# A change to a kernel

A Trainium2 kernel in raw Bass. Each change is traced through the code before it is run; then its result is given, and at the end why.

## The inputs

From the reference program:

~~~python
D_MODEL = 1024
BATCH = 1
SEQ = 512
DEPTH = 1
HEAD_DIM = 64
ROPE_THETA = 10000.0
NORM_EPS = 1e-6
NEG = -1e30
NSA_HEADS = 12
NSA_KV_GROUPS = 3
NSA_HPG = NSA_HEADS // NSA_KV_GROUPS
CMP_BLOCK = 32
CMP_STRIDE = 16
CMP_HIDDEN = 256
SLC_BLOCK = 64
SLC_TOPK = 16
WIN_SIZE = 512
SLC_Q_BLOCK = 64
WIN_Q_BLOCK = 128
DIL_PAIRS = ((128, 1), (512, 4), (2048, 16))
DIL_GROUPS = len(DIL_PAIRS)
DIL_HPG = 4
DIL_HEADS = DIL_GROUPS * DIL_HPG
DIL_NKEYS = max(w // d + 1 for w, d in DIL_PAIRS)
DIL_Q_BLOCK = 128
D_FF = 4 * D_MODEL
Q_A_COLS = NSA_HEADS * HEAD_DIM
KV_A_COLS = NSA_KV_GROUPS * HEAD_DIM
GATE_A_COLS = 3 * NSA_HEADS
QKV_B_COLS = DIL_HEADS * HEAD_DIM
IN_SIZES = (Q_A_COLS, KV_A_COLS, KV_A_COLS, KV_A_COLS, KV_A_COLS, KV_A_COLS, KV_A_COLS,
            GATE_A_COLS, QKV_B_COLS, QKV_B_COLS, QKV_B_COLS, D_MODEL, D_MODEL)
IN_COLS = sum(IN_SIZES)
SPLIT_POINTS = tuple(int(c) for c in np.cumsum(IN_SIZES)[:-1])
DEPTH_2 = 2
DIFF_HEADS = 4
SB_HEADS = 8
def setup_inputs(seed=0):
    out = dict(first_inputs(seed))
    for name, value in second_inputs(seed + 1).items():
        if name != "x":
            out[name + "_2"] = value
    return out
def setup_inputs(seed=0):
    import zlib
    import numpy as np
    out = dict(_drawn_inputs(seed))
    spreads = {}
    factors = {'norm1_g': 8.0,
     'q_norm_a': 8.0,
     'k_norm_cmp': 8.0,
     'k_norm_slc': 8.0,
     'k_norm_win': 8.0,
     'cmp_k_pos': 4.713,
     'q_norm_b': 8.0,
     'k_norm_b': 8.0,
     'norm2_g': 2.931,
     'norm_attn_2': 4.731,
     'b_gate_2': 8.0,
     'diff_lambda_2': 5.814,
     'diff_subln_2': 29.142,
     'norm_ffn_2': 4.293,
     'norm_final_2': 7.961}
    for name, (base, spread) in spreads.items():
        noise = np.random.default_rng([zlib.crc32(name.encode()), seed]).standard_normal(out[name].shape)
        drawn = base * np.exp(spread * noise) if base else spread * noise
        out[name] = __import__('jax').numpy.asarray(drawn.astype(out[name].dtype))
    for name, factor in factors.items():
        out[name] = (out[name] * factor).astype(out[name].dtype)
    return out
~~~

## The kernel

This version passes the check below. Parts that the changes do not touch are left out, as marked.

~~~python
from contextlib import ExitStack
import concourse.bass as bass
from concourse import mybir
F32 = mybir.dt.float32
F32R = mybir.dt.float32r
BF16 = mybir.dt.bfloat16
ALU = mybir.AluOpType
ACT = mybir.ActivationFunctionType
AX_X = mybir.AxisListType.X
P = 128
S = 512
D = 1024
QT = S // P
KT = D // P
HD = 64
HALF = HD // 2
# ... lines 17 to 23 stand in the diff
CMP_N, CMP_PAD, CMP_STRIDE, CMP_LEN = 31, 32, 16, 32
CMP_HID = 256
DIL_GROUPS, DIL_HPG = 3, 4
BLK = 4
RAW_RING, SPLIT_RING = 2, 3
# ... lines 29 to 31 left out
N_MASK = 7
# ... lines 33 to 35 left out
M_ALL = N_MASK * P + QT * CMP_PAD
class Block:
    def __init__(self, pieces, split=True):
        self.pieces, self.split = pieces, split
        self.kts = max(p[5] + p[2] for p in pieces)
        self.width = max(p[6] + p[4] for p in pieces)
class Panel:
    def __init__(self, blocks, width, kts=None, rope=None, turn=False, twice=False, query=False, dest=None, tile0=0,
                 col=0, src=None, up=False, group=0, tiles=0, split_at=None):
        self.blocks, self.width, self.kts = blocks, width, kts
        self.rope, self.turn, self.twice, self.query = rope, turn, twice, query
        self.dest, self.tile0, self.col, self.src = dest, tile0, col, src
# ... lines 48 to 52 left out
        at, ps = 0, []
# ... lines 54 to 58 left out
    return Panel(blocks, at, kts=kts, **what)
def make_plan():
    w = "w_in"
    qa, kc, ks, vs, kw, vw, gn = 0, 768, 1152, 1344, 1536, 1728, 1920
# ... lines 63 to 66 left out
            panel([(w, qa, 512)], rope=G_QA, dest="qa", tile0=0, query=True),
            panel([(w, qa + 512, 256)], rope=G_QA, dest="qa", tile0=4, query=True),
            panel([(w, ks, 192)], rope=G_KS, dest="ks", tile0=0, twice=True),
            panel([(w, kw, 192)], rope=G_KW, dest="kw", tile0=0, twice=True),
# ... lines 71 to 115 left out
    for kind, panels, how in first + layer:
# ... lines 117 to 130 left out
def attention_units(who):
    units, sets = [], 0
    for i in range(QT):
# ... lines 134 to 146 stand in the diff
                for g in range(DIL_GROUPS):
                    for hh in range(2):
                        j0 = max(0, i - 1) if g == 0 else 0
                        off, own = ((BAND, CAUSAL), (MOD4, MOD4C), (MOD16, MOD16C))[g]
                        units.append(dict(i=i, h=g * DIL_HPG + h0 + hh, br=g, set=sets, slot=g * 2 + hh, size=6, vd=HD,
                                          head0=h0, width=(i + 1 - j0) * P, j0=j0, nj=i + 1 - j0,
                                          masks=[((j - j0) * P, own if j == i else off) for j in range(j0, i + 1)]))
                sets += 1
        if who == "diff":
            for h0 in range(0, 4, 2):
                for hh in range(2):
                    for c in range(2):
                        units.append(dict(i=i, h=(h0 + hh) * 2 + c, br=c, set=sets, slot=hh * 2 + c, size=4, vd=P,
                                          head0=h0, width=w, j0=0, nj=i + 1, masks=diag))
                sets += 1
        if who == "stick":
            for h in range(8):
# ... lines 164 to 169 stand in the diff
    stages = first + layer
    blocks, n_split, n_direct = [], 0, 0
    layer_block0 = None
    for n, (kind, panels, how) in enumerate(stages):
# ... lines 174 to 184 left out
        last = n == len(first) - 1 or n == len(stages) - 1 or stages[n + 1][0] == "compress"
# ... lines 186 to 188 left out
    def adds(stage):
        kind, panels, how = stage
# ... lines 191 to 205 left out
        if kind == "attend":
            units, sets = attention_units(how["who"])
            n = len(units)
            a.update(scores=n, probs=n, probs_turned=n, pT_act=n // 2, pT_dve=n // 2, outs=n, combined=sets)
            if how["who"] == "stick":
# ... lines 211 to 216 stand in the diff
                a.update(lam_dots=1, lam_exps=1)
        if kind == "subln":
            a.update(squares=1, mean=1, root=1, roped=1)
# ... lines 220 to 230 left out
        a.update(split_blocks=spl)
# ... lines 232 to 235 left out
    for n, st in enumerate(stages):
# ... lines 237 to 241 left out
    def value(st, name, n, loop):
        v = st[2]["base"].get(name, 0) + n
        return v if loop is None else v + loop * per_layer[name]
    with ExitStack() as ctx:
        def sb(name, shape, dt=F32, scope=ctx):
            return scope.enter_context(nc.sbuf_tensor(name, shape, dt))
# ... lines 248 to 255 left out
        masks = sb("masks", [P, M_ALL], BF16)
        ident_b = sb("ident_b", [P, P], BF16)
        gains = sb("gains", [P, 6, HD])
        gcos, gsin = sb("gcos", [P, QT, HD]), sb("gsin", [P, QT, HD])
        small = sb("small", [P, 192])
# ... lines 261 to 263 left out
        pos_col = sb("pos_col", [P, 2, 16])
        w2_sb = sb("w2_sb", [P, 2, 2, HD])
        lam_in = sb("lam_in", [P, 4 * HD])
        lam_init = sb("lam_init", [P, 2])
# ... lines 268 to 273 stand in the diff
            stage_s, stage_t = sb("stage_s", [P, QT, BANK], F32, r), sb("stage_t", [P, QT, BANK], F32, r)
            stage_u = sb("stage_u", [P, QT, BANK], F32, r)
        with ExitStack() as r:
# ... lines 277 to 287 stand in the diff
            stick_after = sb("stick_after", [P, 2, BANK], F32, r)
        sb("mid_space", [P, 2 * KT * S])
        dest = {}
        with ExitStack() as r:
# ... lines 292 to 298 stand in the diff
                                       sb("hid_h", [P, 2, 192], F32, r2))
                cmp_b = sb("cmp_b", [P, 2, 2], F32, r2)
                kc_n, kc_t = sb("kc_n", [P, HD], F32, r2), sb("kc_t", [P, HD], F32, r2)
                kc_u = sb("kc_u", [P, 2 * HD], F32, r2)
            with ExitStack() as r2:
                y_nsa = sb("y_nsa", [P, QT, 768], F32, r2)
        with ExitStack() as r:
            dest["qb"], dest["kb"] = sb("q_dil", [P, 6, S], F32, r), sb("k_dil", [P, 6, S], F32, r)
            v_dil = sb("v_dil", [P, QT, 768], F32, r)
# ... lines 308 to 320 stand in the diff
        with ExitStack() as r:
            gate_T = sb("gate_T", [P, 16, S], F32, r)
            part_a, part_b = sb("part_a", [P, 2, S], F32, r), sb("part_b", [P, 2, S], F32, r)
# ... lines 324 to 328 left out
        ps = [ctx.enter_context(nc.psum_tensor(f"bank{b}", [P, BANK], F32)) for b in range(8)]
# ... lines 330 to 334 left out
        setup = sem("setup")
# ... lines 336 to 342 stand in the diff
        stored = sem("stored")
        block = ctx.enter_context(nc.Block())
        def staging(st):
            return dict(nsa=(stage_s, stage_t, stage_u), dil=stage_dil, diff=(stage_s, stage_t, stage_u),
# ... lines 347 to 363 left out
        class Splitter:
            def __init__(self, eng, which):
                self.eng, self.which, self.next = eng, which, 0
            def upto(self, st, n, loop):
                while self.next < min(n, st[2]["spl_ahead"]):
# ... lines 369 to 371 left out
                    if self.which == "hi":
                        self.eng.wait_ge(landed[b.raw % RAW_RING], landing(b, loop))
                        if b.spl >= SPLIT_RING:
                            self.eng.wait_ge(products, of_blocks(b.spl - SPLIT_RING + 1, 4, loop))
                        nc.scalar.activation(w_hi[:, slot, 0:n_el], raw[:, b.raw % RAW_RING, 0:n_el],
                                             ACT.Copy).then_inc(w_hi_ready, 1)
                    else:
                        self.eng.wait_ge(w_hi_ready, of_blocks(b.spl + 1, 1, loop))
# ... lines 380 to 396 left out
        def bufs(who):
            return dict(nsa=nsa_bufs, dil=dil_bufs, diff=two_bufs, stick=two_bufs)[who]
# ... lines 399 to 411 stand in the diff
            def loads(bs, loop):
# ... lines 413 to 429 left out
        def _(act):
            spl = Splitter(act, "hi")
            def norm(st, loop):
                for i in range(QT):
                    if i:
                        act.wait_ge(sm["squares"], value(st, "squares", i, loop))
                    nc.scalar.activation(square_junk[:, :], x_sb[:, i, :], ACT.Square,
                                         accum_out=small[:, i:i + 1]).then_inc(sm["squares"], 1)
# ... lines 438 to 444 left out
            def proj(st, loop):
# ... lines 446 to 462 left out
                for k, p in enumerate(panels):
# ... lines 464 to 470 left out
                    for i in range(QT):
# ... lines 472 to 479 left out
                        elif p.twice and not roped:
# ... lines 481 to 483 left out
                            ins = nc.scalar.activation(pair[:, :, 1, :], heads, ACT.Copy)
                        else:
                            to = stage_s if roped else stage_u
                            scale = HD ** -0.5 if p.query and not (roped and p.rope >= 0) else 1.0
                            ins = nc.scalar.activation(to[:, i, 0:p.width], b[:, 0:p.width], ACT.Copy, scale=scale)
                        ins.then_inc(sm["staged"], 1)
# ... lines 490 to 503 left out
            def compress(st, loop):
                for kv in range(2):
# ... lines 506 to 517 stand in the diff
                probs, pT, parts = bufs(who)
# ... lines 519 to 525 stand in the diff
                        src = ps[s % 4][:, 0:W]
                        if s >= 4:
                            act.wait_ge(sm["probs_turned"], value(st, "probs_turned", s - 3, loop))
                        if who == "stick":
                            if s >= 2:
                                act.wait_ge(sm["stick_scan"], value(st, "stick_scan", s - 1, loop))
                            act.wait_ge(sm["scores"], value(st, "scores", s + 1, loop))
# ... lines 533 to 538 stand in the diff
                            act.wait_ge(sm["negmax"], value(st, "negmax", s + 1, loop))
                            nc.scalar.activation(probs[:, s % 4, 0:W], src, ACT.Exp,
# ... lines 541 to 551 stand in the diff
                act.wait_ge(sm["mean"], value(st, "mean", 1, loop))
                nc.scalar.activation(small[:, 16:32], small[:, 16:32], ACT.Sqrt).then_inc(sm["root"], 1)
            def gates(st, loop):
                for k, p in enumerate(st[1]):
                    spl.upto(st, last_block(p) + SPLIT_RING, loop)
                    for q in range(4):
                        act.wait_ge(products, bank_count(p, q, loop))
                        t = 4 * k + q
                        nc.scalar.activation(gate_T[:, t, :], ps[bank_set(k) + q][:, :], ACT.Sigmoid,
                                             bias=bgate[:, t:t + 1] if st[2]["bias"] else 0.0
                                             ).then_inc(sm["gated"], 1)
            def mix(st, loop):
                for k, p in enumerate(st[1]):
                    spl.upto(st, last_block(p) + SPLIT_RING, loop)
                    for q in range(2):
                        t = 2 * k + q
                        act.wait_ge(sm["mixed"], value(st, "mixed", t + 1, loop))
                        nc.scalar.activation(h_hi[:, t, :], part_a[:, t % 2, :],
                                             ACT.Copy).then_inc(sm["split_hi"], 1)
            def add(st, loop):
# ... lines 572 to 627 left out
        def _(pool):
# ... lines 629 to 717 left out
            pool.dma_start(g_final[:, :], A["norm_final_2"].unsqueeze(0).to_broadcast([P, D])).then_inc(consts_in, 16)
        @block.vector
        def _(dve):
# ... lines 721 to 728 left out
            def norm(st, loop):
                dve.wait_ge(sm["squares"], value(st, "squares", QT, loop))
                nc.vector.tensor_scalar(small[:, 4:8], small[:, 0:4], 1.0 / D, EPS, ALU.mult,
                                        ALU.add).then_inc(sm["mean"], 1)
                dve.wait_ge(sm["root"], value(st, "root", 1, loop))
                nc.vector.reciprocal(small[:, 0:4], small[:, 4:8])
                dve.drain()
# ... lines 736 to 738 left out
            def proj(st, loop):
                stage_s, stage_t, stage_u = staging(st)
# ... lines 741 to 746 stand in the diff
                    if p.rope is None:
# ... lines 748 to 755 left out
                    if p.rope != now:
# ... lines 757 to 770 left out
                        dve.drain()
# ... lines 772 to 805 left out
            def compress(st, loop):
# ... lines 807 to 827 left out
                dve.drain()
                nc.vector.tensor_tensor(kc_t[n, :], kc_n[n, :], kc_n[n, :], ALU.mult)
                dve.drain()
                nc.vector.tensor_reduce(small[n, 0:1], kc_t[n, :], AX_X, ALU.add)
                dve.drain()
                nc.vector.tensor_scalar(small[n, 1:2], small[n, 0:1], 1.0 / HD, EPS, ALU.mult,
                                        ALU.add).then_inc(sm["mean"], 1)
                dve.wait_ge(sm["root"], value(st, "root", 1, loop))
                nc.vector.reciprocal(small[n, 2:3], small[n, 1:2])
                dve.drain()
                nc.vector.scalar_tensor_tensor(kc_n[n, :], kc_n[n, :], small[n, 2:3], gains[n, G_KC, :], ALU.mult,
                                               ALU.mult)
                dve.drain()
# ... lines 841 to 843 left out
                dve.drain()
                nc.vector.tensor_tensor(kc_n[n, :], kc_n[n, :], tables[n, C_COSC:C_COSC + HD], ALU.mult)
                dve.drain()
                nc.vector.tensor_tensor(kc_u[n, 0:HD], kc_n[n, :], kc_t[n, :], ALU.add)
                nc.vector.tensor_tensor(kc_u[n, HD:P], kc_n[n, :], kc_t[n, :], ALU.add).then_inc(sm["roped"], 1)
                shut = g_nsa[:, 0, :].rearrange("p (h b) -> p h b", b=3)[:, :, 0]
                nc.vector.tensor_scalar(shut, shut, tables[:, C_VALID:C_VALID + 1], None, ALU.mult)
            def combine(st, loop, who, u, half):
# ... lines 852 to 858 stand in the diff
                    dve.drain()
                    nc.vector.tensor_tensor(small[:, 0:6].rearrange("p (g h) -> p g h", g=3),
                                            small[:, 8:10].unsqueeze(1).to_broadcast([P, 3, 2]),
# ... lines 862 to 878 stand in the diff
                    dve.drain()
                    nc.vector.tensor_reduce(small[:, 30:32], small[:, 24:30].rearrange("p (g h) -> p h g", g=3), AX_X,
                                            ALU.add)
# ... lines 882 to 888 stand in the diff
                    nc.vector.reciprocal(w[:, 0:4], den[:, 0:4])
                    dve.drain()
                    odd = w[:, 1:4:2]
                    nc.vector.tensor_scalar(odd, odd, sub_col[:, 2:3], None, ALU.mult)
                dve.drain()
                cols = n * u["vd"]
                nc.vector.tensor_tensor(parts[:, 0:cols].rearrange("p (n d) -> p n d", n=n),
                                        bank[:, 0:cols].rearrange("p (n d) -> p n d", n=n),
                                        w[:, 0:n].unsqueeze(2).to_broadcast([P, n, u["vd"]]),
                                        ALU.mult).then_inc(sm["combined"], 1)
                dve.drain()
                if who == "diff":
                    pr = parts[:, 0:512].rearrange("p (h c d) -> p h c d", h=2, c=2)
# ... lines 902 to 908 stand in the diff
            def attend(st, loop):
# ... lines 910 to 918 stand in the diff
                    nc.vector.tensor_tensor(prod, lam[:, :, 0, :], lam[:, :, 1, :], ALU.mult)
                    dve.drain()
                    nc.vector.tensor_reduce(small[:, 0:2], prod, AX_X, ALU.add).then_inc(sm["lam_dots"], 1)
                    dve.wait_ge(sm["lam_exps"], value(st, "lam_exps", 1, loop))
                    nc.vector.tensor_tensor(sub_col[:, 3:4], small[:, 3:4], small[:, 2:3], ALU.subtract)
                    dve.drain()
# ... lines 925 to 931 stand in the diff
                        if who == "stick":
                            dve.wait_ge(sm["probs"], value(st, "probs", s + 1, loop))
                            if s >= 2:
                                dve.wait_ge(sm["stick_weights"], value(st, "stick_weights", s - 1, loop))
# ... lines 936 to 952 stand in the diff
                y = y_two[:, :, :].rearrange("p i n -> p (i n)")
                nc.vector.tensor_tensor(sq, y, y, ALU.mult)
                dve.drain()
                nc.vector.tensor_reduce(small[:, 0:16], sq.rearrange("p (n d) -> p n d", d=P), AX_X,
                                        ALU.add).then_inc(sm["squares"], 1)
                dve.drain()
                nc.vector.tensor_scalar(small[:, 16:32], small[:, 0:16], 1.0 / P, EPS, ALU.mult,
                                        ALU.add).then_inc(sm["mean"], 1)
                dve.wait_ge(sm["root"], value(st, "root", 1, loop))
                nc.vector.reciprocal(small[:, 32:48], small[:, 16:32])
                dve.drain()
# ... lines 964 to 1052 left out
        def _(pe):
# ... lines 1054 to 1099 left out
                            pe.wait_ge(sm["turned"], value(st, "turned", tiles - 3, loop))
# ... lines 1101 to 1125 left out
            def compress(st, loop):
                b0 = st[1][0].blocks
                for kv in range(2):
                    if kv:
                        pe.wait_ge(sm["hidden"], value(st, "hidden", 1, loop))
                    for half in range(2):
# ... lines 1132 to 1134 left out
                        for ht in range(2):
                            for k in range(8):
# ... lines 1137 to 1140 left out
                                ins = nc.tensor.matmul(ps[2 + ht][:, 0:1], w[:, k, ht * P:(ht + 1) * P],
                                                       pos_col[:, kv, kt:kt + 1], start=kt == 0, stop=kt == 15)
                        ins.then_inc(direct_used, 1)
                    ins = nc.tensor.matmul(ps[7][0:2, 0:2], ident[:, 0:2], ident[:, 0:2], start=True, stop=True)
                    ins.then_inc(sm["hidden_ps"], 1)
                pe.wait_ge(sm["hidden"], value(st, "hidden", 1, loop))
                for ht in range(2):
                    ins = nc.tensor.matmul(ps[4][0:96, 0:HD], hid_h[:, 0, ht * 96:ht * 96 + 96], w2_sb[:, 0, ht, :],
# ... lines 1149 to 1159 stand in the diff
                                    ident[0:96, 0:96]).then_inc(sm["turned_ps"], 1)
            def operands(who, u):
                i, h, br = u["i"], u["h"], u["br"]
                r = slice(HD * (h % 2), HD * (h % 2) + HD)
                n, kn = slice(i * P, (i + 1) * P), slice(u["j0"] * P, (i + 1) * P)
# ... lines 1165 to 1174 stand in the diff
                            lambda j: v_dil[:, j, h * HD:(h + 1) * HD])
                c = (h // 2) * P if who == "diff" else h * HD
                return dest["dq"][r, h // 2, n], dest["dk"][r, h // 2, kn], lambda j: v_two[:, j, c:c + u["vd"]]
            def attend(st, loop):
# ... lines 1179 to 1198 stand in the diff
                            pe.wait_ge(sm["stick_weights"], value(st, "stick_weights", t + 1, loop))
                        else:
                            pe.wait_ge(sm["probs"], value(st, "probs", t + 1, loop))
                        if t >= 2:
                            if t % 2:
                                pe.wait_ge(sm["pT_dve"], value(st, "pT_dve", t // 2, loop))
# ... lines 1205 to 1231 stand in the diff
                    if k >= 2:
                        pe.wait_ge(sm["gated"], value(st, "gated", 4 * (k - 1), loop))
                    gemm(st, p, bank_set(k), h_hi, h_lo, False, loop)
            def mix(st, loop):
                for k, p in enumerate(st[1]):
                    cut, k_at, base = p.split_at, 0, bank_set(k)
                    if k >= 2:
                        pe.wait_ge(sm["parts"], value(st, "parts", 2 * (k - 1), loop))
                    for b in p.blocks:
                        pe.wait_ge(w_lo_ready, of_blocks(b.spl + 1, 1, loop))
                        slot = b.spl % SPLIT_RING
                        hi, lo = view(w_hi, slot, b), view(w_lo, slot, b)
                        parts = [(0, 0, cut), (2, cut, KT)]
                        parts = [(o, max(a, k_at), min(e, k_at + b.kts), a, e) for o, a, e in parts]
                        parts = [x for x in parts if x[1] < x[2]]
                        for o, ka, kb, a, e in parts:
                            for q in range(2):
# ... lines 1249 to 1257 left out
                                ins.then_inc(products, 4 // (2 * len(parts)))
# ... lines 1259 to 1322 left out
    masks = np.concatenate([np.where(m, 0.0, NEG) for m in seen], 1).astype(np.float32)
# ... lines 1324 to 1326 left out
    return dict(tables=tables, masks=masks, lam_inits=lam)
# ... lines 1328 to 1342 left out
~~~

## The check

Each version is built for the chip and then run in the instruction-level simulator with its race detector on. The run must end, and the outputs must be finite and agree with the reference within bounds. A version can fail by a data race, a semaphore race, a deadlock, NaN or inf, wrong values, a read of memory that it has not written, or a refusal by the build. The simulator fills memory that was never written with NaN and refuses most reads of bytes that still belong to an earlier tile.

## Change 1, to the kernel above

~~~diff
--- before.py
+++ after.py
@@ -17,7 +17,8 @@
 EPS = 1e-6
 BANK = 512
 NEG = -1e30
-FF1 = 4 * D
+CMP_HEADS = 4
+LAG_TURN, LAG_OUT = 3, 5
 FF2 = 2816
 LAYERS = 2
 NSA_HEADS, NSA_GROUPS = 12, 3
@@ -134,13 +135,15 @@
         w = (i + 1) * P
         diag = [(i * P, CAUSAL)]
         if who == "nsa":
-            for h0 in range(0, NSA_HEADS, 2):
-                for br in range(3):
-                    for hh in range(2):
-                        h = h0 + hh
-                        units.append(dict(i=i, h=h, br=br, set=sets, slot=br * 2 + hh, size=6, vd=HD, head0=h0,
-                                          width=CMP_PAD if br == 0 else w, j0=0, nj=1 if br == 0 else i + 1,
-                                          masks=[(0, N_MASK + i)] if br == 0 else diag))
+            for h0 in range(0, NSA_HEADS, CMP_HEADS):
+                units.append(dict(i=i, h=h0, br=0, set=sets, slot=0, size=CMP_HEADS, vd=HD, head0=h0, cmp=True,
+                                  width=P, j0=0, nj=1))
+                sets += 1
+            for h0 in range(0, NSA_HEADS, 4):
+                for br in range(2):
+                    for hh in range(4):
+                        units.append(dict(i=i, h=h0 + hh, br=br, set=sets, slot=br * 4 + hh, size=8, vd=HD, head0=h0,
+                                          width=w, j0=0, nj=i + 1, masks=diag))
                 sets += 1
         if who == "dil":
             for h0 in range(0, DIL_HPG, 2):
@@ -164,6 +167,9 @@
                 units.append(dict(i=i, h=h, br=0, set=sets, slot=h, size=8, vd=HD, head0=0,
                                   width=w, j0=0, nj=i + 1, masks=[(i * P, STRICT)]))
             sets += 1
+    for s, u in enumerate(units):
+        u.setdefault("cmp", False)
+        u["ends_set"] = s == len(units) - 1 or units[s + 1]["set"] != u["set"]
     return units, sets
 def build(nc, A, out):
     first, layer = make_plan()
@@ -211,6 +217,8 @@
                 a.update(stick_scan=n, stick_weights=n)
             else:
                 a.update(negmax=n)
+            if how["who"] == "nsa":
+                a.update(cmp_den=3 * QT)
             if how["who"] == "dil":
                 a.update(lse_gap=sets, lse_exp=sets)
             if how["who"] == "diff":
@@ -268,6 +276,8 @@
         negmax_t = sb("negmax_t", [P, 2, 8])
         den_t = sb("den_t", [P, 2, 8])
         ident = tables[:, C_ID:C_ID + P]
+        def four(t):
+            return [t[:, n, :] for n in range(4)]
         with ExitStack() as r:
             m_hi, m_lo = sb("m_hi", [P, KT, S], F32R, r), sb("m_lo", [P, KT, S], F32R, r)
         with ExitStack() as r:
@@ -277,11 +287,14 @@
             h_nat = sb("h_nat", [P, QT, D], F32, r)
             square_junk = sb("square_junk", [P, D], F32, r)
         with ExitStack() as r:
-            nsa_bufs = (sb("nsa_probs", [P, 4, BANK], F32, r), sb("nsa_pT", [P, 2, BANK], F32, r),
+            nsa_bufs = (sb("nsa_probs", [P, 4, BANK], F32, r), four(sb("nsa_pT", [P, 4, BANK], F32, r)),
                         sb("nsa_parts", [P, 512], F32, r))
+            cmp_x = sb("cmp_x", [P, NSA_GROUPS, P], F32, r)
         with ExitStack() as r:
             sb("m_hi_six", [P, 6, S], F32, r)
             dil_pT = sb("dil_pT", [P, 2, BANK], F32, r)
+            sb("m_lo_six", [P, 6, S], F32, r)
+            dil_pT2 = sb("dil_pT2", [P, 2, BANK], F32, r)
         with ExitStack() as r:
             sb("m_hi_first", [P, 4, S], F32, r)
             stick_rem = sb("stick_rem", [P, 2, BANK], F32, r)
@@ -292,7 +305,7 @@
             dest["qa"], dest["ks"], dest["kw"] = (sb("q_nsa", [P, 6, S], F32, r), sb("k_slc", [P, 3, S], F32, r),
                                                   sb("k_win", [P, 3, S], F32, r))
             v_nsa, g_nsa = sb("v_nsa", [P, QT, 384], F32, r), sb("g_nsa", [P, QT, 36], F32, r)
-            kc_T, vc = sb("kc_T", [P, 96], F32, r), sb("vc", [CMP_PAD, 3, HD], F32, r)
+            kc_T, vc = sb("kc_T", [P, 3, 2, CMP_PAD], F32, r), sb("vc", [P, 3, CMP_HEADS, HD], F32, r)
             with ExitStack() as r2:
                 cmp_in = sb("cmp_in", [P, 6, S + 16], F32, r2)
                 hid_z, hid_s, hid_h = (sb("hid_z", [P, 192], F32, r2), sb("hid_s", [P, 192], F32, r2),
@@ -308,13 +321,13 @@
             with ExitStack() as r2:
                 stage_dil = tuple(sb(f"stage_dil_{n}", [P, QT, 256], F32, r2) for n in "stu")
             with ExitStack() as r2:
-                dil_bufs = (sb("dil_probs", [P, 4, BANK], F32, r2), dil_pT,
+                dil_bufs = (sb("dil_probs", [P, 4, BANK], F32, r2), [dil_pT[:, 0, :], dil_pT[:, 1, :], dil_pT2[:, 0, :], dil_pT2[:, 1, :]],
                             sb("dil_parts", [P, 512], F32, r2))
                 y_dil = sb("y_dil", [P, QT, 256], F32, r2)
         with ExitStack() as r:
             dest["dq"], dest["dk"] = sb("q_two", [P, 4, S], F32, r), sb("k_two", [P, 4, S], F32, r)
             v_two = sb("v_two", [P, QT, 512], F32, r)
-            two_bufs = (sb("two_probs", [P, 4, BANK], F32, r), sb("two_pT", [P, 2, BANK], F32, r),
+            two_bufs = (sb("two_probs", [P, 4, BANK], F32, r), four(sb("two_pT", [P, 4, BANK], F32, r)),
                         sb("two_parts", [P, 512], F32, r))
             y_two = sb("y_two", [P, QT, 512], F32, r)
             stage_two = two_bufs[0]
@@ -336,7 +349,7 @@
         names = ("squares mean root scaled turned_ps turned split_hi split_lo staged crossed roped hidden_ps hidden "
                  "gate_arg gate_sig cmp_ps cmp_v cmp_bias scores probs probs_turned pT_act pT_dve outs combined "
                  "stick_scan stick_weights negmax lse_gap lse_exp lam_dots lam_exps gated parts mixed added "
-                 "acted out_ready").split()
+                 "acted out_ready cmp_den").split()
         sm = {n: sem(n) for n in names}
         sm["stage_end"] = stage_end
         sm["direct_used"] = direct_used
@@ -399,13 +412,10 @@
         def evac(eng, st, loop, units, t, pT, copy, args, name):
             u = units[t]
             eng.wait_ge(sm["probs_turned"], value(st, "probs_turned", t + 1, loop))
-            if t >= 2:
-                eng.wait_ge(sm["outs"], value(st, "outs", t - 1, loop))
-            if u["width"] == CMP_PAD:
-                o, i = pT[0:CMP_PAD, t % 2, 0:P], ps[4 + t % 2][0:CMP_PAD, 0:P]
-            else:
-                o, i = pT[:, t % 2, 0:u["nj"] * P], ps[4 + t % 2][:, 0:u["nj"] * P]
-            copy(o, i, *args).then_inc(sm[name], 1)
+            if t >= 4:
+                eng.wait_ge(sm["outs"], value(st, "outs", t - 3, loop))
+            n = slice(0, u["nj"] * P)
+            copy(pT[t % 4][:, n], ps[4 + t % 2][:, n], *args).then_inc(sm[name], 1)
         @block.sync
         def _(sp):
             sp.dma_start(x_sb[:, :, :], A["x"][0].rearrange("(i p) n -> p i n", p=P)).then_inc(x_in, 16)
@@ -506,12 +516,19 @@
                     act.wait_ge(sm["gate_arg"], value(st, "gate_arg", kv + 1, loop))
                     nc.scalar.activation(hid_s[:, :], hid_s[:, :], ACT.Sigmoid).then_inc(sm["gate_sig"], 1)
                 act.wait_ge(sm["cmp_ps"], value(st, "cmp_ps", 2, loop))
-                nc.scalar.activation(vc[:, :, :], ps[5][0:CMP_PAD, 0:192].rearrange("p (g d) -> p g d", g=3),
-                                     ACT.Copy).then_inc(sm["cmp_v"], 1)
+                for n in range(CMP_HEADS):
+                    r = slice(n * CMP_PAD, (n + 1) * CMP_PAD)
+                    ins = nc.scalar.activation(vc[r, :, n, :], ps[5][r, 0:192].rearrange("p (g d) -> p g d", g=3),
+                                               ACT.Copy)
+                ins.then_inc(sm["cmp_v"], 1)
                 act.wait_ge(sm["mean"], value(st, "mean", 1, loop))
                 nc.scalar.activation(small[0:96, 1:2], small[0:96, 1:2], ACT.Sqrt).then_inc(sm["root"], 1)
                 act.wait_ge(sm["turned_ps"], value(st, "turned_ps", 1, loop))
-                nc.scalar.activation(kc_T[:, :], ps[6][:, 0:96], ACT.Copy).then_inc(sm["turned"], 1)
+                for n in range(2):
+                    r = slice(n * HD, (n + 1) * HD)
+                    ins = nc.scalar.activation(kc_T[r, :, n, :],
+                                               ps[6][r, 0:96].rearrange("p (g c) -> p g c", g=3), ACT.Copy)
+                ins.then_inc(sm["turned"], 1)
             def attend(st, loop):
                 who = st[2]["who"]
                 units, sets = attention_units(who)
@@ -519,7 +536,7 @@
                 if who == "diff":
                     act.wait_ge(sm["lam_dots"], value(st, "lam_dots", 1, loop))
                     nc.scalar.activation(small[:, 2:4], small[:, 0:2], ACT.Exp).then_inc(sm["lam_exps"], 1)
-                for s in range(len(units) + 4):
+                for s in range(len(units) + LAG_OUT):
                     if s < len(units):
                         u = units[s]
                         W, o = u["width"], u["set"]
@@ -533,6 +550,10 @@
                             nc.scalar.activation(probs[:, s % 4, 0:W], src, ACT.Sigmoid)
                             nc.scalar.activation(stick_rem[:, s % 2, 0:W], src, ACT.Sigmoid,
                                                  scale=-1.0).then_inc(sm["probs"], 1)
+                        elif u["cmp"]:
+                            act.wait_ge(sm["negmax"], value(st, "negmax", s + 1, loop))
+                            nc.scalar.activation(probs[:, s % 4, 0:W], cmp_x[:, u["h"] // CMP_HEADS, :],
+                                                 ACT.Exp).then_inc(sm["probs"], 1)
                         else:
                             if u["slot"] == 0 and o >= 2:
                                 act.wait_ge(sm["combined"], value(st, "combined", o - 1, loop))
@@ -541,11 +562,11 @@
                                                  bias=negmax_t[:, o % 2, u["slot"]:u["slot"] + 1],
                                                  accum_out=den_t[:, o % 2, u["slot"]:u["slot"] + 1]
                                                  ).then_inc(sm["probs"], 1)
-                    t = s - 2
+                    t = s - LAG_TURN
                     if 0 <= t < len(units) and t % 2 == 0:
                         evac(act, st, loop, units, t, pT, nc.scalar.activation, (ACT.Copy,), "pT_act")
-                    if who == "dil" and s >= 3 and s - 3 < len(units) and units[s - 3]["slot"] == 5:
-                        o = units[s - 3]["set"]
+                    if who == "dil" and s >= 2 and s - 2 < len(units) and units[s - 2]["ends_set"]:
+                        o = units[s - 2]["set"]
                         act.wait_ge(sm["lse_gap"], value(st, "lse_gap", o + 1, loop))
                         nc.scalar.activation(small[:, 0:6], small[:, 0:6], ACT.Exp).then_inc(sm["lse_exp"], 1)
             def subln(st, loop):
@@ -741,6 +762,8 @@
                 n_root, n_rope, staged, tiles, now, prev = 0, 0, 0, 0, None, None
                 if st is first[1]:
                     nc.vector.memset(cmp_in[:, :, S - 1:S + 16], 0.0)
+                    nc.vector.memset(kc_T[:, :, :, :], 0.0)
+                    nc.vector.memset(vc[:, :, :, :], 0.0)
                 for k, p in enumerate(st[1]):
                     spl.upto(st, last_block(p) + SPLIT_RING, loop)
                     staged += QT
@@ -852,7 +875,9 @@
                 o, i, h0, n = u["set"], u["i"], u["head0"], u["size"]
                 probs, pT, parts = bufs(who)
                 bank, den, nm = ps[6 + o % 2], den_t[:, o % 2, :], negmax_t[:, o % 2, :]
-                w = small[:, 16:22]
+                if u["cmp"]:
+                    den = small[:, 64 + u["h"]:64 + u["h"] + CMP_HEADS]
+                w = small[:, 16:24]
                 if who == "dil" and half == 0:
                     nc.vector.tensor_reduce(small[:, 8:10], nm[:, 0:6].rearrange("p (g h) -> p h g", g=3), AX_X,
                                             ALU.min)
@@ -862,17 +887,25 @@
                                             nm[:, 0:6].rearrange("p (g h) -> p g h", g=3),
                                             ALU.subtract).then_inc(sm["lse_gap"], 1)
                     return
-                dve.wait_ge(sm["outs"], value(st, "outs", u["last"] + 1, loop))
+                dve.wait_ge(sm["outs"], value(st, "outs", u["at"] + 1, loop))
                 if who == "stick":
                     nc.vector.tensor_copy(y_two[:, i, :], bank[:, :]).then_inc(sm["combined"], 1)
                     return
                 if who == "nsa":
-                    nc.vector.reciprocal(small[:, 10:16], den[:, 0:6])
+                    gate = g_nsa[:, i, :].rearrange("p (h b) -> p b h", b=3)
+                    nc.vector.reciprocal(small[:, 8:8 + n], den[:, 0:n])
                     dve.drain()
-                    nc.vector.tensor_tensor(w.rearrange("p (b h) -> p b h", b=3),
-                                            small[:, 10:16].rearrange("p (b h) -> p b h", b=3),
-                                            g_nsa[:, i, 3 * h0:3 * h0 + 6].rearrange("p (h b) -> p b h", b=3),
-                                            ALU.mult)
+                    if u["cmp"]:
+                        nc.vector.tensor_tensor(w[:, 0:n], small[:, 8:8 + n], gate[:, 0, h0:h0 + n], ALU.mult)
+                        dve.drain()
+                        nc.vector.tensor_tensor(y_nsa[:, i, h0 * HD:(h0 + n) * HD].rearrange("p (n d) -> p n d", n=n),
+                                                bank[:, 0:n * HD].rearrange("p (n d) -> p n d", n=n),
+                                                w[:, 0:n].unsqueeze(2).to_broadcast([P, n, HD]),
+                                                ALU.mult).then_inc(sm["combined"], 1)
+                        return
+                    nc.vector.tensor_tensor(w.rearrange("p (b h) -> p b h", b=2),
+                                            small[:, 8:16].rearrange("p (b h) -> p b h", b=2),
+                                            gate[:, 1:3, h0:h0 + 4], ALU.mult)
                 if who == "dil":
                     dve.wait_ge(sm["lse_exp"], value(st, "lse_exp", o + 1, loop))
                     nc.vector.tensor_tensor(small[:, 24:30], small[:, 0:6], den[:, 0:6], ALU.mult)
@@ -882,7 +915,7 @@
                     dve.drain()
                     nc.vector.reciprocal(small[:, 32:34], small[:, 30:32])
                     dve.drain()
-                    nc.vector.tensor_tensor(w.rearrange("p (g h) -> p g h", g=3),
+                    nc.vector.tensor_tensor(w[:, 0:6].rearrange("p (g h) -> p g h", g=3),
                                             small[:, 0:6].rearrange("p (g h) -> p g h", g=3),
                                             small[:, 32:34].unsqueeze(1).to_broadcast([P, 3, 2]), ALU.mult)
                 if who == "diff":
@@ -902,7 +935,13 @@
                     nc.vector.tensor_tensor(y_two[:, i, h0 * P:(h0 + 2) * P].rearrange("p (h d) -> p h d", h=2),
                                             pr[:, :, 0, :], pr[:, :, 1, :], ALU.add)
                     return
-                y = (y_nsa if who == "nsa" else y_dil)[:, i, h0 * HD:(h0 + 2) * HD]
+                if who == "nsa":
+                    y = y_nsa[:, i, h0 * HD:(h0 + 4) * HD]
+                    for br in range(2):
+                        nc.vector.tensor_tensor(y, y, parts[:, 256 * br:256 * br + 256], ALU.add)
+                        dve.drain()
+                    return
+                y = y_dil[:, i, h0 * HD:(h0 + 2) * HD]
                 nc.vector.tensor_tensor(y, parts[:, 0:128], parts[:, 128:256], ALU.add)
                 dve.drain()
                 nc.vector.tensor_tensor(y, y, parts[:, 256:384], ALU.add)
@@ -910,9 +949,8 @@
                 who = st[2]["who"]
                 units, sets = attention_units(who)
                 pT = bufs(who)[1]
-                last = {u["set"]: s for s, u in enumerate(units)}
-                for u in units:
-                    u["last"] = last[u["set"]]
+                for s, u in enumerate(units):
+                    u["at"] = s
                 if who == "diff":
                     lam = lam_in[:, :].rearrange("p (a b d) -> p a b d", a=2, b=2)
                     prod = bufs(who)[2][:, 0:2 * HD].rearrange("p (a d) -> p a d", a=2)
@@ -925,7 +963,7 @@
                     nc.vector.tensor_tensor(sub_col[:, 2:3], sub_col[:, 3:4], lam_init[:, 0:1], ALU.subtract)
                     nc.vector.tensor_tensor(sub_col[:, 1:2], sub_col[:, 0:1], lam_init[:, 1:2], ALU.mult)
                     dve.drain()
-                for s in range(len(units) + 5):
+                for s in range(len(units) + LAG_OUT + 1):
                     if s < len(units):
                         u = units[s]
                         W, o = u["width"], u["set"]
@@ -936,17 +974,34 @@
                             rem = stick_rem[:, s % 2, 0:W][:, ::-1]
                             nc.vector.tensor_tensor_scan(stick_after[:, s % 2, 0:W][:, ::-1], rem, rem, 1.0,
                                                          ALU.mult, ALU.min).then_inc(sm["stick_scan"], 1)
+                        elif u["cmp"]:
+                            dve.wait_ge(sm["scores"], value(st, "scores", s + 1, loop))
+                            maps = ps[s % 4][:, 0:W].rearrange("p (h c) -> p h c", c=CMP_PAD)
+                            g = u["h"] // CMP_HEADS
+                            nm = small[:, 80 + CMP_HEADS * g:80 + CMP_HEADS * (g + 1)]
+                            nc.vector.tensor_reduce(nm, maps, AX_X, ALU.max, negate=True)
+                            dve.drain()
+                            nc.vector.tensor_tensor(cmp_x[:, g, :].rearrange("p (h c) -> p h c", c=CMP_PAD), maps,
+                                                    nm.unsqueeze(2).to_broadcast([P, CMP_HEADS, CMP_PAD]),
+                                                    ALU.add).then_inc(sm["negmax"], 1)
                         else:
                             dve.wait_ge(sm["scores"], value(st, "scores", s + 1, loop))
                             nc.vector.tensor_reduce(negmax_t[:, o % 2, u["slot"]:u["slot"] + 1], ps[s % 4][:, 0:W],
                                                     AX_X, ALU.max, negate=True).then_inc(sm["negmax"], 1)
-                    t = s - 2
+                    if 1 <= s <= len(units) and units[s - 1]["cmp"]:
+                        u = units[s - 1]
+                        dve.wait_ge(sm["probs"], value(st, "probs", s, loop))
+                        nc.vector.tensor_reduce(small[:, 64 + u["h"]:64 + u["h"] + CMP_HEADS],
+                                                bufs(who)[0][:, (s - 1) % 4, 0:u["width"]].rearrange(
+                                                    "p (h c) -> p h c", c=CMP_PAD), AX_X,
+                                                ALU.add).then_inc(sm["cmp_den"], 1)
+                    t = s - LAG_TURN
                     if 0 <= t < len(units) and t % 2 == 1:
                         evac(dve, st, loop, units, t, pT, nc.vector.tensor_copy, (), "pT_dve")
-                    if who == "dil" and 0 <= s - 2 < len(units) and units[s - 2]["slot"] == 5:
-                        combine(st, loop, who, units[s - 2], 0)
-                    c = s - 4
-                    if 0 <= c < len(units) and c == units[c]["last"]:
+                    if who == "dil" and 0 <= s - 1 < len(units) and units[s - 1]["ends_set"]:
+                        combine(st, loop, who, units[s - 1], 0)
+                    c = s - LAG_OUT - 1
+                    if 0 <= c < len(units) and units[c]["ends_set"]:
                         combine(st, loop, who, units[c], 1)
             def subln(st, loop):
                 sq = bufs("diff")[0][:, :, :].rearrange("p a b -> p (a b)")
@@ -1149,11 +1204,12 @@
                                            start=ht == 0, stop=ht == 1)
                 ins.then_inc(sm["cmp_ps"], 1)
                 pe.wait_ge(sm["hidden"], value(st, "hidden", 2, loop))
-                for g in range(3):
-                    for ht in range(2):
-                        ins = nc.tensor.matmul(ps[5][0:CMP_PAD, g * HD:(g + 1) * HD],
-                                               hid_h[:, 1, ht * 96 + g * 32:ht * 96 + g * 32 + 32], w2_sb[:, 1, ht, :],
-                                               start=ht == 0, stop=ht == 1)
+                for copy in range(CMP_HEADS):
+                    for g in range(3):
+                        for ht in range(2):
+                            ins = nc.tensor.matmul(ps[5][copy * CMP_PAD:(copy + 1) * CMP_PAD, g * HD:(g + 1) * HD],
+                                                   hid_h[:, 1, ht * 96 + g * 32:ht * 96 + g * 32 + 32],
+                                                   w2_sb[:, 1, ht, :], start=ht == 0, stop=ht == 1)
                 ins.then_inc(sm["cmp_ps"], 1)
                 pe.wait_ge(sm["roped"], value(st, "roped", 1, loop))
                 nc.tensor.transpose(ps[6][:, 0:96], kc_u[0:96, :],
@@ -1165,10 +1221,8 @@
                 if who == "nsa":
                     g = h // (NSA_HEADS // NSA_GROUPS)
                     q = dest["qa"][r, h // 2, n]
-                    if br == 0:
-                        return q, kc_T[r, g * CMP_PAD:(g + 1) * CMP_PAD], lambda j: vc[:, g, :]
-                    k = dest["ks" if br == 1 else "kw"][r, g, kn]
-                    c = 192 * (br - 1) + g * HD
+                    k = dest["ks" if br == 0 else "kw"][r, g, kn]
+                    c = 192 * br + g * HD
                     return q, k, lambda j: v_nsa[:, j, c:c + HD]
                 if who == "dil":
                     return (dest["qb"][r, h // 2, n], dest["kb"][r, h // 2, kn],
@@ -1179,20 +1233,30 @@
                 who = st[2]["who"]
                 units, sets = attention_units(who)
                 probs, pT, _ = bufs(who)
-                for s in range(len(units) + 3):
+                for s in range(len(units) + LAG_OUT):
                     if s < len(units):
                         u = units[s]
-                        q, k, _v = operands(who, u)
                         if s >= 4:
                             pe.wait_ge(sm["probs"], value(st, "probs", s - 3, loop))
-                        nc.tensor.matmul(ps[s % 4][:, 0:u["width"]], q, k, start=True, stop=False)
-                        for n, (c, m) in enumerate(u["masks"]):
-                            wdt = CMP_PAD if m >= N_MASK else P
-                            m0 = m * P if m < N_MASK else N_MASK * P + (m - N_MASK) * CMP_PAD
-                            ins = nc.tensor.matmul(ps[s % 4][:, c:c + wdt], ident_b[:, :], masks[:, m0:m0 + wdt],
-                                                   start=False, stop=n == len(u["masks"]) - 1)
+                        if u["cmp"]:
+                            m0 = N_MASK * P + u["i"] * CMP_PAD
+                            nc.tensor.matmul(ps[s % 4][:, 0:u["width"]].rearrange("p (h c) -> p h c", c=CMP_PAD),
+                                             ident_b[:, :], masks[:, m0:m0 + CMP_PAD].unsqueeze(1).to_broadcast(
+                                                 [P, CMP_HEADS, CMP_PAD]), start=True, stop=False)
+                            for n in range(CMP_HEADS // 2):
+                                ins = nc.tensor.matmul(ps[s % 4][:, 2 * n * CMP_PAD:2 * (n + 1) * CMP_PAD],
+                                                       dest["qa"][:, u["h"] // 2 + n, u["i"] * P:(u["i"] + 1) * P],
+                                                       kc_T[:, u["h"] // CMP_HEADS, :, :].rearrange("p a c -> p (a c)"),
+                                                       start=False, stop=n == CMP_HEADS // 2 - 1)
+                        else:
+                            q, k, _v = operands(who, u)
+                            nc.tensor.matmul(ps[s % 4][:, 0:u["width"]], q, k, start=True, stop=False)
+                            for n, (c, m) in enumerate(u["masks"]):
+                                ins = nc.tensor.matmul(ps[s % 4][:, c:c + P], ident_b[:, :],
+                                                       masks[:, m * P:(m + 1) * P],
+                                                       start=False, stop=n == len(u["masks"]) - 1)
                         ins.then_inc(sm["scores"], 1)
-                    t = s - 2
+                    t = s - LAG_TURN
                     if 0 <= t < len(units):
                         u = units[t]
                         if who == "stick":
@@ -1205,27 +1269,30 @@
                             else:
                                 pe.wait_ge(sm["pT_act"], value(st, "pT_act", t // 2, loop))
                         for j in range(u["nj"]):
-                            if u["width"] == CMP_PAD:
-                                ins = nc.tensor.transpose(ps[4 + t % 2][0:CMP_PAD, 0:P], probs[:, t % 4, 0:CMP_PAD],
-                                                          ident)
-                            else:
-                                ins = nc.tensor.transpose(ps[4 + t % 2][:, j * P:(j + 1) * P],
-                                                          probs[:, t % 4, j * P:(j + 1) * P], ident)
+                            ins = nc.tensor.transpose(ps[4 + t % 2][:, j * P:(j + 1) * P],
+                                                      probs[:, t % 4, j * P:(j + 1) * P], ident)
                         ins.then_inc(sm["probs_turned"], 1)
-                    v = s - 3
+                    v = s - LAG_OUT
                     if 0 <= v < len(units):
                         u = units[v]
-                        values = operands(who, u)[2]
+                        if u["cmp"]:
+                            pe.wait_ge(sm["cmp_den"], value(st, "cmp_den", u["i"] * 3 + u["h"] // CMP_HEADS + 1, loop))
                         if v % 2:
                             pe.wait_ge(sm["pT_dve"], value(st, "pT_dve", v // 2 + 1, loop))
                         else:
                             pe.wait_ge(sm["pT_act"], value(st, "pT_act", v // 2 + 1, loop))
                         if u["slot"] == 0 and u["set"] >= 2:
                             pe.wait_ge(sm["combined"], value(st, "combined", u["set"] - 1, loop))
-                        o = ps[6 + u["set"] % 2][:, u["slot"] * u["vd"]:(u["slot"] + 1) * u["vd"]]
-                        for j in range(u["nj"]):
-                            l = pT[0:CMP_PAD, v % 2, 0:P] if u["width"] == CMP_PAD else pT[:, v % 2, j * P:(j + 1) * P]
-                            ins = nc.tensor.matmul(o, l, values(u["j0"] + j), start=j == 0, stop=j == u["nj"] - 1)
+                        if u["cmp"]:
+                            ins = nc.tensor.matmul(ps[6 + u["set"] % 2][:, 0:CMP_HEADS * HD], pT[v % 4][:, 0:P],
+                                                   vc[:, u["h"] // CMP_HEADS, :, :].rearrange("p h d -> p (h d)"),
+                                                   start=True, stop=True)
+                        else:
+                            values = operands(who, u)[2]
+                            o = ps[6 + u["set"] % 2][:, u["slot"] * u["vd"]:(u["slot"] + 1) * u["vd"]]
+                            for j in range(u["nj"]):
+                                ins = nc.tensor.matmul(o, pT[v % 4][:, j * P:(j + 1) * P], values(u["j0"] + j),
+                                                       start=j == 0, stop=j == u["nj"] - 1)
                         ins.then_inc(sm["outs"], 1)
             def gates(st, loop):
                 for k, p in enumerate(st[1]):
~~~

### Trace

1. Hunks in order.
- Constants: `FF1` goes; `CMP_HEADS = 4`, `LAG_TURN, LAG_OUT = 3, 5` arrive.
- `attention_units`: nsa gets 3 compressed units per `i`, each its own set, then 3 sets of 8 units; `ends_set` is added.
- `adds`: `cmp_den=3 * QT`.
- Buffers: `four`, four-deep pT for nsa, dil and two; `cmp_x`; `dil_pT2`; new shapes of `kc_T` and `vc`.
- Semaphore `cmp_den`.
- `evac`: pT slot `t % 4`, wait `outs` at `t - 3`.
- ACT compress: four copies into `vc`, two into `kc_T`.
- ACT attend: cmp branch from `cmp_x`, new lags, dil `lse_exp` at lag 2.
- DVE: memsets of `kc_T`, `vc`; combine for cmp and 8-wide sets; negmax, `cmp_x`, `cmp_den`; combine at lag 6.
- PE: replicated `vc` product into bank 5, block-diagonal scores, transposes at lag 3, outs at lag 5.

2. Buffers. m_hi plus m_lo hold 2 x 8 x 512 x 4 = 32 KiB per partition. The nsa set takes 8 + 8 + 2 + 1.5 = 19.5 KiB, inside it. For dil, 12 + 4 + 12 + 4 = 32 KiB, so `dil_pT2` ends exactly at the end of m_lo. The `two_pT` growth is 4 KiB; the enclosing total cannot be formed from the printed lines.

3. Is `kc_T` written everywhere it is read? The DVE memset covers [128, 3, 2, 32]; ACT then writes rows 0-63 at n=0 and rows 64-127 at n=1. The other quarters stay zero, giving the block-diagonal operand. A unit's product `dest["qa"][:, pair, ...]` against 64 columns yields two heads. `vc` is also zeroed, then rows 32n..32n+31 receive head n's copy. The product with the transposed [128, 128] probs selects each head's own values. ACT's copies follow `cmp_ps` and `turned_ps`, which lie behind the whole projection stage and DVE's `roped` increment, so the memsets are ordered ahead.

4. PSUM flags of the cmp scores. The mask product has `start=True` over 128 fp32 columns, and two products with `start=False` add over columns 0-63 and 64-127. The Trainium skill (PSUM — Partial Sum Buffer) says a matmul without the first flag adds where the bit is set; the mask product set all 128 columns. The broadcast mask is a moving operand with a zero step in the free dimension, partition from dim 0. In bank 5, outputs start at partitions 0, 32, 64, 96, one quadrant each, so groups do not clear each other across copies. Closed.

5. cmp softmax. DVE waits `scores`, reduces, drains, writes `cmp_x[:, g]`, increments `negmax`; ACT waits `negmax` s+1. Reuse of `cmp_x[:, g]` comes 27 units later, behind `probs` waits through PE's scores. The sum reads `probs` after the `probs` wait, and PE's out waits for `cmp_den`; the later reuse of the slot stays ordered: unit s+4's probs needs `probs_turned` s+1, not `cmp_den`, but DVE increments `negmax` for s+4 only after its iteration s+1, where the sum was issued. The landing of that sum is not traced further.

6. pT ring. Evac of t waits `outs` = t-3, meaning unit t-4 has been used; PE issues that out in its iteration t+1, and evac sits in iteration t+3. Transpose t waits for the evac of t-2, made in iteration t+1. No cycle among these alone.

7. Dil. Half 0 of a set runs at last+1, half 1 at last+6, next half 0 at last+7. `small[:, 0:6]` is therefore read by half 1 before the next half 0 overwrites it. ACT's `lse_exp` at iteration last+2 finds `lse_gap` from DVE's last+1. Closed.

8. Now the `combined` waits with one-unit sets. Nsa, i=0: unit 0 is set 0, unit 1 set 1, unit 2 set 2, all cmp. Unit 3 is set 3, slot 0 (`slot=br * 4 + hh`), not cmp. Does ACT's guard still fit? It reads `if u["slot"] == 0 and o >= 2: act.wait_ge(sm["combined"], value(st, "combined", o - 1, loop))`. With o = 3, ACT in iteration s=3 waits for two combines past the base, i.e. sets 0 and 1.

9. Who makes them? DVE combines set 0 with c=0 at s=6 (`c = s - LAG_OUT - 1`) and set 1 at s=7. The combine starts with `dve.wait_ge(sm["outs"], value(st, "outs", u["at"] + 1, loop))`, so set 0 needs outs = 1.

10. Who makes outs = 1? PE in iteration s=5, v=0. Before the matmul it executes `pe.wait_ge(sm["pT_act"], value(st, "pT_act", v // 2 + 1, loop))`, which is pT_act = 1.

11. Who makes pT_act = 1? Only ACT's `evac` for t=0, since `t % 2 == 0` is ACT's share. With `t = s - LAG_TURN`, t=0 comes at s=3, after the probs block of that same iteration. ACT is held in that block at step 8's wait, so it never issues the evac.

12. Is there another way out? PE's transpose of unit 0 happens in iteration 3 after scores 3, so `probs_turned` = 1 arrives, but no other engine increments pT_act. PE iterations 3 and 4 finish (transposes 0 and 1 need probs 1 and 2, both made). In iteration 5 PE issues scores 5 (probs 2 present) and transpose 2 (probs 3 and pT_act 1 needed: `t >= 2`, t even waits pT_act = t // 2 = 1). So PE in fact stops at transpose 2, earlier than the out, on the same semaphore. DVE advances to the wait for scores 7 or for an evac and stops.

13. Cycle: ACT waits combined +2; DVE's combine waits outs +1; PE waits pT_act +1; that increment lies behind ACT's wait in ACT's own stream. ACT's queue is strict FIFO by the Trainium skill (TensorE: Matmul & The Clock Gate). Base offsets cannot satisfy it: `value` adds the stage's own count to the base, and these are the stage's first increments.

14. Before the change, unit 6o waited for the set whose last unit was 6(o-1)-1, six units back, with its combine at lag 4, so the guard was met. The one-unit sets and the longer lag removed that distance.

15. Weighing: the circular wait depends on no schedule and is met in the first nsa attention stage, at the fourth unit. Spaces, flags and operands earlier in the stream showed nothing on the printed lines; remaining uses of `FF1` cannot be seen. The run is expected to stop with ACT, PE and DVE waiting on each other.

Verdict before the run: it deadlocks (chance of passing: 3 in 100).

### Result

The version deadlocked.

~~~text
DeadlockException: Deadlock detected!
simulate(): machine quiescent with 10 timeline(s) still parked — deadlock:
  Core 0: ACT waits for DVE, DVE waits for PE, PE waits for ACT.
  The program has branches, so an instruction said to be still to come may never run.
  Core 0: ACT is stuck at I-1091 (EventSemaphore, just before kernel.py:561): combined (Sem135) is 0 and must be >= 2. DVE I-4900 (TensorTensor, kernel.py:901) would add 1, but comes 6 instructions after I-4892, where DVE is stuck; 43 more instructions would add to it.
  Core 0: DVE is stuck at I-4892 (TensorReduce, kernel.py:989): scores (Sem129) is 6 and must be >= 7. PE I-8740 (Matmult, kernel.py:1255) would add 1, but comes 4 instructions after I-8734, where PE is stuck; 213 more instructions would add to it.
  Core 0: PE is stuck at I-8734 (Matmult, kernel.py:1272): pT_act (Sem132) is 0 and must be >= 1. ACT I-1094 (Activation, kernel.py:418) would add 1, but comes 2 instructions after I-1091, where ACT is stuck; 109 more instructions would add to it.
  Core 0: PL is stuck at I-4112 (EventSemaphore, just before kernel.py:664): stage_end (Sem109) is 13 and must be >= 16. ACT I-1576 (Drain, just before kernel.py:453) would add 1, but c
~~~

## Trying a fix

Steps 8 to 13 name it: ACT's `combined` wait for 2 is the `o - 1` guard at set 3, PE's `pT_act` wait for 1 is step 12's. The guard protects `den_t`, which compressed sets never use, so it should skip those three sets.

~~~diff
--- before.py
+++ after.py
@@ -556,6 +556,7 @@
                                                  ACT.Exp).then_inc(sm["probs"], 1)
                         else:
-                            if u["slot"] == 0 and o >= 2:
-                                act.wait_ge(sm["combined"], value(st, "combined", o - 1, loop))
+                            done = o - (NSA_HEADS // CMP_HEADS if units[s - 1]["cmp"] else 1)
+                            if u["slot"] == 0 and done > 0:
+                                act.wait_ge(sm["combined"], value(st, "combined", done, loop))
                             act.wait_ge(sm["negmax"], value(st, "negmax", s + 1, loop))
                             nc.scalar.activation(probs[:, s % 4, 0:W], src, ACT.Exp,
~~~

Set 3 now waits for nothing; set 9, at unit 30, waits for 6 combines, and set 5's comes at DVE step 32 from an out at PE step 31, whose `pT_act` 14 was issued at ACT step 29. Set 5's `den_t` is read first. Later sets keep `o - 1`; diff's guard also resolves at lag 6. Hidden faults in the unreached outs, combines and stick stage remain the main risk. Chance of passing: 82 in 100.

The patched version failed with a data race.

~~~text
RaceCondition: Single-core race (core 0)
READ(negmax_t) without proper synchronization with prior op WRITE(negmax_t) which is DVE instruction #464, but this READ is only synchronized with DVE instructions through #463.
Prior Instruction I-5646 : DVE TensorReduce wait:S[scores]>=114 out=[dt.float32@negmax_t_set+5:[[16, 128], [1, 1]]] in=[dt.float32@bank1_set:[[512, 128], [1, 128]]] op=AluOpType.max axis=AxisListType.X negate=True  update:S[negmax]++1
Current Instruction I-5651 : DVE TensorReduce out=[dt.float32@small_set+8:[[192, 128], [1, 2]]] in=[dt.float32@negmax_t_set:[[16, 128], [1, 2], [2, 3]]] op=AluOpType.min axis=AxisListType.X 
~~~

### A second try, on top of the first

The run shows the first fault gone: nsa attention no longer deadlocks, and a race that it hid shows. The writer, waiting for `scores` 114, is the sixth dil unit after nsa's 108, slot 5 of set 0 (`negmax_t` offset 5). The reader is half 0's `ALU.min` over all six slots of `nm`, also on DVE. Change 1 moved half 0 from `s - 2` to `s - 1`, one iteration after that write. The evac there, t = 3, waits `probs_turned` 4; PE's transpose saw `pT_dve` 1, issued before unit 5's reduction, so the order likely ends at #463. Program order alone does not make the value visible. A drain before the read supplies the order and keeps the new lag. Other printed DVE reads have a drain or a semaphore chain.

~~~diff
--- before.py
+++ after.py
@@ -881,4 +881,5 @@
                 w = small[:, 16:24]
                 if who == "dil" and half == 0:
+                    dve.drain()
                     nc.vector.tensor_reduce(small[:, 8:10], nm[:, 0:6].rearrange("p (g h) -> p h g", g=3), AX_X,
                                             ALU.min)
~~~

The drain finishes all six `negmax` reductions before the minimum and the subtraction read them. It waits only for DVE's own issued work, so it adds no cross-engine edge, count or space. ACT's `lse_gap` wait at the next iteration still resolves, and half 1 is unaffected. Diff and stick have not been reached; their waits and buffer reuse were recounted without a fault, but left-out lines keep a risk there. Chance of passing: 83 in 100.

The patched version passed the check.

The run confirms both patches together, diff and stick included; it was not on a chip. Each cures its fault and keeps the change; the drain makes half 0 also wait for the newer DVE work already issued. "Later sets keep `o - 1`" is false: sets 15 and 21 also use `o - 3`. "Other printed DVE reads have a drain or a semaphore chain" is unshown for subln's `y_two`: its order rests on unprinted lines.

## Why change 1 failed

The deciding rule comes from the code: an increment placed behind a wait on its own in-order queue cannot satisfy that wait. Before the change, a combine at lag 4 put set o-2's at DVE iteration 6o-3, ahead of ACT's iteration 6o. The Trainium skill (Debugging Trainium Hangs) names unsatisfiable waits as a hang cause, so a chip would hang too; not run.

The second rule is the one that the race message applies: a DVE result that a later DVE instruction reads needs a drain or a semaphore chain that covers its writer. At the old lag, half 0 ran two iterations after a set's last unit. That unit is odd, so DVE's own evacuation of it came first in the same iteration. It waited for the unit's transpose, which follows its `probs` and so its `negmax`. With `LAG_TURN` at 3 and half 0 one iteration earlier, the evacuation just ahead of it belongs to a unit two before the last, and the chain no longer reaches the last reduction.

The trace in hindsight. The forecast was right. Steps 8 to 13 decided it, and step 12 corrected step 10 to the exact PE stop, the transpose of unit 2. The message settles step 12's alternative for DVE: it is `scores` 7. Step 14 is false in "six units back": unit 6o minus unit 6(o-1)-1 is seven. Step 5 left the landing of the `cmp_den` sum untraced; the patched version ran it without a race. Step 7's "Closed" covered `small[:, 0:6]` but not the shorter distance between the `negmax_t` writes and the dil read of `nm`, which raced once the deadlock was gone. Step 15 left uses of `FF1` open; the build and the passing run settle that.

To carry over. When a change shortens some sets in a pipelined loop and changes its lags, recompute for each kept buffer-reuse wait the iteration that satisfies it, and check that no increment it depends on lies behind the wait on the same queue. Then check each same-engine read that moved closer to its write for a drain or a semaphore chain that still covers the writer.
